# Reordered attention-block steps on VectorE, GpSimd and TensorE, with the output-consumed and gate-free handshakes moved onto a shared completion semaphore

A Trainium2 kernel in raw Bass, reviewed for correctness before it was run.

## The reference

~~~python
import math
import jax, jax.numpy as jnp
from jax import lax
import numpy as np
D_MODEL = 1024
BATCH = 1
SEQ = 1024
DEPTH = 2
CHUNK = 64
Q_BLOCK = 128
HEAD_DIM = 64
N_FOX_HEADS = D_MODEL // HEAD_DIM
FOX_WIDTH = N_FOX_HEADS * HEAD_DIM
N_DIFF_HEADS = D_MODEL // (2 * HEAD_DIM)
DIFF_QK_WIDTH = N_DIFF_HEADS * HEAD_DIM
DIFF_V_DIM = 2 * HEAD_DIM
DIFF_WIDTH = N_DIFF_HEADS * DIFF_V_DIM
N_A_LAYERS = DEPTH // 2
N_B_LAYERS = DEPTH - N_A_LAYERS
NUM_BUCKETS = 32
MAX_DISTANCE = 128
RMS_EPS = 1e-6
NEG_INF = -1e30
kernel_name = "yoco_fox_diffattn_hybrid"
def _rms_norm(t, g):
    tf = t.astype(jnp.float32)
    y = tf * lax.rsqrt(jnp.mean(tf * tf, axis=-1, keepdims=True) + RMS_EPS)
    return (y * g.astype(jnp.float32)).astype(t.dtype)
def _split_heads(t, n_heads, dim):
    b, s, _ = t.shape
    return t.reshape(b, s, n_heads, dim).transpose(0, 2, 1, 3)
def _to_blocks(t):
    b, h, s = t.shape[:3]
    nblk = s // Q_BLOCK
    t = t.reshape((b, h, nblk, Q_BLOCK) + t.shape[3:])
    return jnp.moveaxis(t, 2, 0)
def _merge_blocks(o):
    nblk, b, h, qb, dh = o.shape
    return o.transpose(1, 0, 3, 2, 4).reshape(b, nblk * qb, h * dh)
def _t5_bucket(rel):
    half = NUM_BUCKETS // 2
    max_exact = half // 2
    ret = jnp.where(rel > 0, half, 0)
    n = jnp.abs(rel)
    n_f = jnp.maximum(n, 1).astype(jnp.float32)
    large = max_exact + (jnp.log(n_f / max_exact) / math.log(MAX_DISTANCE / max_exact)
                         * (half - max_exact)).astype(jnp.int32)
    large = jnp.minimum(large, half - 1)
    return ret + jnp.where(n < max_exact, n, large)
def _fox_layer(h, g_norm, w_in, b_f, g_q, g_k, w_out):
    b, s, _ = h.shape
    u = _rms_norm(h, g_norm)
    proj = jnp.einsum('bsd,de->bse', u, w_in)
    q, k, v, gate, f_logit = jnp.split(
        proj, [FOX_WIDTH, 2 * FOX_WIDTH, 3 * FOX_WIDTH, 4 * FOX_WIDTH], axis=-1)
    q = _rms_norm(_split_heads(q, N_FOX_HEADS, HEAD_DIM), g_q)
    k = _rms_norm(_split_heads(k, N_FOX_HEADS, HEAD_DIM), g_k)
    v = _split_heads(v, N_FOX_HEADS, HEAD_DIM)
    log_f = jax.nn.log_sigmoid((f_logit + b_f).astype(jnp.float32))
    c = jnp.cumsum(log_f, axis=1).transpose(0, 2, 1)
    key_pos = jnp.arange(s)
    scale = HEAD_DIM ** -0.5
    nblk = s // Q_BLOCK
    def block(args):
        qb, cb, i = args
        qpos = i * Q_BLOCK + jnp.arange(Q_BLOCK)
        sc = jnp.einsum('bhqd,bhkd->bhqk', qb, k).astype(jnp.float32) * scale
        sc = sc + cb[..., :, None] - c[..., None, :]
        sc = jnp.where(key_pos[None, :] <= qpos[:, None], sc, NEG_INF)
        p = jax.nn.softmax(sc, axis=-1)
        return jnp.einsum('bhqk,bhkd->bhqd', p.astype(v.dtype), v)
    o = lax.map(block, (_to_blocks(q), _to_blocks(c), jnp.arange(nblk)))
    o = _merge_blocks(o) * jax.nn.silu(gate)
    return h + jnp.einsum('bse,ed->bsd', o, w_out)
def _shared_kv(h, g_norm, w_kv, g_k):
    u = _rms_norm(h, g_norm)
    kv = jnp.einsum('bsd,de->bse', u, w_kv)
    k1, k2, v = jnp.split(kv, [DIFF_QK_WIDTH, 2 * DIFF_QK_WIDTH], axis=-1)
    k1 = _rms_norm(_split_heads(k1, N_DIFF_HEADS, HEAD_DIM), g_k[0])
    k2 = _rms_norm(_split_heads(k2, N_DIFF_HEADS, HEAD_DIM), g_k[1])
    v = _split_heads(v, N_DIFF_HEADS, DIFF_V_DIM)
    return k1, k2, v
def _diff_layer(h, k1, k2, v, rel_bias, g_norm, w_in, g_q, lam_q1, lam_k1,
                lam_q2, lam_k2, g_sub, w_out, lambda_init):
    b, s, _ = h.shape
    u = _rms_norm(h, g_norm)
    proj = jnp.einsum('bsd,de->bse', u, w_in)
    q1, q2, gate = jnp.split(proj, [DIFF_QK_WIDTH, 2 * DIFF_QK_WIDTH], axis=-1)
    q1 = _rms_norm(_split_heads(q1, N_DIFF_HEADS, HEAD_DIM), g_q[0])
    q2 = _rms_norm(_split_heads(q2, N_DIFF_HEADS, HEAD_DIM), g_q[1])
    lam = (jnp.exp(jnp.sum(lam_q1.astype(jnp.float32) * lam_k1.astype(jnp.float32)))
           - jnp.exp(jnp.sum(lam_q2.astype(jnp.float32) * lam_k2.astype(jnp.float32)))
           + lambda_init)
    key_pos = jnp.arange(s)
    scale = HEAD_DIM ** -0.5
    nblk = s // Q_BLOCK
    def block(args):
        q1b, q2b, i = args
        qpos = i * Q_BLOCK + jnp.arange(Q_BLOCK)
        bucket = _t5_bucket(key_pos[None, :] - qpos[:, None])
        bias = rel_bias[bucket].astype(jnp.float32).transpose(2, 3, 0, 1)
        mask = (key_pos[None, :] // CHUNK) <= (qpos[:, None] // CHUNK)
        s1 = jnp.einsum('bhqd,bhkd->bhqk', q1b, k1).astype(jnp.float32) * scale + bias[0]
        s2 = jnp.einsum('bhqd,bhkd->bhqk', q2b, k2).astype(jnp.float32) * scale + bias[1]
        p = (jax.nn.softmax(jnp.where(mask, s1, NEG_INF), axis=-1)
             - lam * jax.nn.softmax(jnp.where(mask, s2, NEG_INF), axis=-1))
        return jnp.einsum('bhqk,bhkv->bhqv', p.astype(v.dtype), v)
    o = lax.map(block, (_to_blocks(q1), _to_blocks(q2), jnp.arange(nblk)))
    o = _rms_norm(o, g_sub) * (1.0 - lambda_init)
    o = _merge_blocks(o) * jax.nn.silu(gate)
    return h + jnp.einsum('bse,ed->bsd', o, w_out)
def setup_inputs(seed: int = 0) -> dict:
    key = jax.random.key(seed)
    ks = jax.random.split(key, 24)
    f32 = jnp.float32
    D = D_MODEL
    a_in_cols = 4 * FOX_WIDTH + N_FOX_HEADS
    b_in_cols = 2 * DIFF_QK_WIDTH + DIFF_WIDTH
    kv_cols = 2 * DIFF_QK_WIDTH + DIFF_WIDTH
    def nrm(k, shape, scale):
        return jax.random.normal(k, shape, f32) * scale
    def gain(k, shape):
        return 1.0 + 0.05 * jax.random.normal(k, shape, f32)
    return {
        "x": jax.random.normal(ks[0], (BATCH, SEQ, D), f32),
        "a_norm": gain(ks[1], (N_A_LAYERS, D)),
        "a_w_in": nrm(ks[2], (N_A_LAYERS, D, a_in_cols), D ** -0.5),
        "a_b_f": jax.random.uniform(ks[3], (N_A_LAYERS, N_FOX_HEADS), f32, 1.0, 4.0),
        "a_q_norm": gain(ks[4], (N_A_LAYERS, HEAD_DIM)),
        "a_k_norm": gain(ks[5], (N_A_LAYERS, HEAD_DIM)),
        "a_w_out": nrm(ks[6], (N_A_LAYERS, FOX_WIDTH, D), FOX_WIDTH ** -0.5),
        "kv_norm": gain(ks[7], (D,)),
        "kv_w": nrm(ks[8], (D, kv_cols), D ** -0.5),
        "kv_k_norm": gain(ks[9], (2, HEAD_DIM)),
        "rel_bias": nrm(ks[10], (NUM_BUCKETS, 2, N_DIFF_HEADS), 0.5),
        "b_norm": gain(ks[11], (N_B_LAYERS, D)),
        "b_w_in": nrm(ks[12], (N_B_LAYERS, D, b_in_cols), D ** -0.5),
        "b_q_norm": gain(ks[13], (N_B_LAYERS, 2, HEAD_DIM)),
        "b_lam_q1": nrm(ks[14], (N_B_LAYERS, HEAD_DIM), 0.1),
        "b_lam_k1": nrm(ks[15], (N_B_LAYERS, HEAD_DIM), 0.1),
        "b_lam_q2": nrm(ks[16], (N_B_LAYERS, HEAD_DIM), 0.1),
        "b_lam_k2": nrm(ks[17], (N_B_LAYERS, HEAD_DIM), 0.1),
        "b_sub_norm": gain(ks[18], (N_B_LAYERS, DIFF_V_DIM)),
        "b_w_out": nrm(ks[19], (N_B_LAYERS, DIFF_WIDTH, D), DIFF_WIDTH ** -0.5),
    }
def reference(x, a_norm, a_w_in, a_b_f, a_q_norm, a_k_norm, a_w_out, kv_norm, kv_w,
              kv_k_norm, rel_bias, b_norm, b_w_in, b_q_norm, b_lam_q1, b_lam_k1,
              b_lam_q2, b_lam_k2, b_sub_norm, b_w_out):
    h = x
    k1 = k2 = v = None
    for layer in range(DEPTH):
        if layer < N_A_LAYERS:
            h = _fox_layer(h, a_norm[layer], a_w_in[layer], a_b_f[layer],
                           a_q_norm[layer], a_k_norm[layer], a_w_out[layer])
            if layer == N_A_LAYERS - 1:
                k1, k2, v = _shared_kv(h, kv_norm, kv_w, kv_k_norm)
        else:
            j = layer - N_A_LAYERS
            lambda_init = 0.8 - 0.6 * math.exp(-0.3 * layer)
            h = _diff_layer(h, k1, k2, v, rel_bias, b_norm[j], b_w_in[j], b_q_norm[j],
                            b_lam_q1[j], b_lam_k1[j], b_lam_q2[j], b_lam_k2[j],
                            b_sub_norm[j], b_w_out[j], lambda_init)
    return h
_drawn_inputs = setup_inputs
def setup_inputs(seed=0):
    import zlib
    import numpy as np
    out = dict(_drawn_inputs(seed))
    spreads = {}
    factors = {'a_q_norm': 6.064,
     'a_k_norm': 5.214,
     'kv_k_norm': 2.72,
     'b_q_norm': 3.099,
     'b_lam_q1': 8.0,
     'b_sub_norm': 3.406}
    for name, (base, spread) in spreads.items():
        noise = np.random.default_rng([zlib.crc32(name.encode()), seed]).standard_normal(out[name].shape)
        drawn = base * np.exp(spread * noise) if base else spread * noise
        out[name] = __import__('jax').numpy.asarray(drawn.astype(out[name].dtype))
    for name, factor in factors.items():
        out[name] = (out[name] * factor).astype(out[name].dtype)
    return out
~~~

## The kernel before

This version passed the check below.

Parts that the change does not touch are left out, as marked.

~~~python
import math
from contextlib import ExitStack
import concourse.bass as bass
from concourse import mybir
P = 128
SEQ = 1024
D_MODEL = 1024
HEAD_DIM = 64
N_FOX_HEADS = D_MODEL // HEAD_DIM
N_DIFF_HEADS = D_MODEL // (2 * HEAD_DIM)
PAIRS = D_MODEL // (2 * HEAD_DIM)
TILES = SEQ // P
K_TILES = D_MODEL // P
CHUNK = 64
NUM_BUCKETS = 32
BANK = 512
OUT_CHUNKS = D_MODEL // BANK
CHUNKS_PER_LAYER = PAIRS + OUT_CHUNKS
RMS_EPS = 1e-6
NEG_INF = -1e30
SCALE = HEAD_DIM ** -0.5
LAMBDA_INIT = 0.8 - 0.6 * math.exp(-0.3)
BAND_LEN = 3 * P
REL_LEN = 2 * BAND_LEN
Q_COL, GATE_COL, K_COL, V_COL = 0, P, 2 * P, 3 * P
PAIR_LOADS = (4, 6)
BIAS_LOADS = (2, 6)
FREE = 1
SPLIT_EARLY = 6
RES_SLOTS = 2
F32 = mybir.dt.float32
F32R = mybir.dt.float32r
BF16 = mybir.dt.bfloat16
ALU = mybir.AluOpType
ACT = mybir.ActivationFunctionType
AX_X = mybir.AxisListType.X
def score_chunks(step):
    return 1 if step < BANK // P else 2
def banks_before(step):
    return sum(score_chunks(s) for s in range(step))
BANKS_PER_PAIR = banks_before(TILES)
# ... lines 42 to 64 left out
def encoder(nc, x, a_norm, a_w_in, a_b_f, a_q_norm, a_k_norm, a_w_out, kv_norm, kv_w,
# ... lines 66 to 68 left out
    def sb(name, shape, dt=F32):
        return ctx.enter_context(nc.sbuf_tensor(name, shape, dt))
    def sem(name):
        return ctx.enter_context(nc.semaphore(name))
    def ps(name, shape, dt=F32):
        return ctx.enter_context(nc.psum_tensor(name, shape, dt))
    x_rows = x.rearrange("b (t p) d -> (b t) p d", p=P)
    out_rows = out.rearrange("b (t p) d -> (b t) p d", p=P)
    hidden = nc.dram_tensor("hidden", [TILES, P, D_MODEL], F32).ap()
    decay_dram = nc.dram_tensor("decay_dram", [N_FOX_HEADS, SEQ], F32).ap()
    far_dram = nc.dram_tensor("far_dram", [2 * N_DIFF_HEADS, REL_LEN], F32).ap()
    band_dram = nc.dram_tensor("band_dram", [2 * N_DIFF_HEADS, P * BAND_LEN], F32).ap()
    with ctx:
# ... lines 82 to 220 left out
        def chunk_no(layer, chunk):
            return chunk + CHUNKS_PER_LAYER * layer
        def block_no(layer, pair, step):
            return TILES * (pair + PAIRS * layer) + step
        def bank_no(layer, pair, uses):
            return BANKS_PER_PAIR * (pair + PAIRS * layer) + uses
        def loads_until(layer, chunk):
            before = 16 * layer * (PAIR_LOADS[0] * PAIRS + OUT_CHUNKS)
            if isinstance(chunk, int) and chunk >= PAIRS:
                return before + 16 * (PAIR_LOADS[layer] * PAIRS + chunk - PAIRS + 1)
            return before + 16 * PAIR_LOADS[layer] * (chunk + 1)
        def over_pairs(eng, body):
            with eng.Fori(0, PAIRS // 2 - 1) as turn:
                for parity in range(2):
                    body(turn * 2 + parity, parity, True)
            body(PAIRS - 2, 0, True)
            body(PAIRS - 1, 1, False)
        def finished(pair, step, has_next):
            if step <= 1:
                return pair, TILES - 2 + step
            return (pair + 1, step - 2) if has_next else None
        def values_part(layer, parity, t, h):
            both = v_parts[:, parity, t, :]
            if layer:
                return both[:, h * P:(h + 1) * P]
            return both.rearrange("p (m h d) -> p m h d", m=2, h=2)[:, :, h, :]
        def value_columns(layer, bank):
            cols = bank[:, V_COL:V_COL + P]
            return cols if layer else cols.rearrange("p (m d) -> p m d", m=2)
        out_both = out_ps[:, 0:2 * P].rearrange("p (m q) -> p m q", m=2)
        out_parts = out_ps[:, :].rearrange("p (m h q) -> p m h q", m=2, h=2)
        block = ctx.enter_context(nc.Block())
        @block.sync
        def _(sp):
# ... lines 255 to 275 left out
            def load_bias(layer, pair):
                if not (layer == 0 and isinstance(pair, int) and pair == 0):
                    for m in range(2):
                        sp.wait_ge(scores_read[m], FREE + bank_no(layer, pair, 0))
                for m in range(2):
                    if layer == 0:
# ... lines 282 to 298 left out
            def store_rows(layer, n):
                half, t = divmod(n, TILES)
                sp.wait_ge(proj_read, tile_no(layer, PAIRS, n) + 1)
                target = (out_rows if layer else hidden)[t][:, half * BANK:(half + 1) * BANK]
                sp.dma_start(target, rows[:, t, half * BANK:(half + 1) * BANK]).then_inc(rows_stored, 16)
# ... lines 304 to 316 left out
            for n, v in enumerate((b_lam_q1, b_lam_k1, b_lam_q2, b_lam_k2)):
                sp.dma_start(lam_vec[:, n, :], v[0:1, :].broadcast_to([P, HEAD_DIM])).then_inc(consts_loaded, 16)
            sp.dma_start(forget_bias[:, :], a_b_f[0].rearrange("(h o) -> h o", o=1)).then_inc(consts_loaded, 16)
            sp.dma_start(rel_table[:, :], rel_bias.rearrange("b m h -> b (m h)")).then_inc(consts_loaded, 16)
# ... lines 321 to 356 left out
        def _(pool):
            def scale_weights(layer, chunk, k_tiles):
                pool.wait_ge(weights_loaded, loads_until(layer, chunk))
                for kt in k_tiles:
# ... lines 361 to 365 left out
                    else:
                        w = w.rearrange("p (g n) -> p g n", g=2)
                        gain = w_gain[:, 1:3, kt:kt + 1].broadcast_to([P, 2, BANK // 2])
                    nc.gpsimd.tensor_tensor(w, w, gain, ALU.mult).then_inc(weights_scaled, 1)
            def row_inverse_rms(layer, t):
                n = TILES * layer + t
                pool.wait_ge(x_sq_ready, n + 1)
                nc.gpsimd.tensor_scalar(x_mean[:, t:t + 1], x_sq[:, t:t + 1], 1.0 / D_MODEL, RMS_EPS,
                                        ALU.mult, ALU.add).then_inc(x_mean_ready, 1)
                pool.wait_ge(x_mean_ready, n + 1)
                nc.gpsimd.tensor_tensor(x_inv[:, t:t + 1], x_mean[:, t:t + 1], neg_half[:, 0:1],
                                        ALU.pow).then_inc(x_inv_ready, 1)
            def inverse_rms(n):
# ... lines 379 to 381 left out
                nc.gpsimd.tensor_tensor(inv_rms[:, :], mean_sq[:, :], neg_half[:, :], ALU.pow).then_inc(inv_rms_ready, 1)
            def inverse_sub_rms(n):
                pool.wait_ge(sub_sq_ready, n + 1)
                nc.gpsimd.tensor_tensor(sub_mean[:, :], sub_sq[:, :], sub_eps[:, :], ALU.add).then_inc(sub_mean_ready, 1)
# ... lines 386 to 404 left out
            for layer in range(2):
# ... lines 406 to 414 left out
                scale_weights(layer, 1, range(K_TILES))
                if layer == 1:
                    for m in range(2):
                        pool.wait_ge(scores_read[m], FREE + bank_no(1, 0, 0))
                    nc.gpsimd.memset(score_bias[0:CHUNK, :, SEQ - CHUNK:SEQ], NEG_INF).then_inc(mask_done, 1)
                else:
                    pool.wait_ge(out_gain_ready, 2)
                def body(pair, parity, has_next):
                    for step in range(TILES):
                        if finished(pair, step, has_next):
                            tile = finished(pair, step, has_next)
                            inverse_rms(block_no(layer, *tile))
                        if 3 <= step < 7:
                            scale_weights(layer, pair + 2, range(2 * step - 6, 2 * step - 4))
                        if layer == 1:
                            inverse_sub_rms(TILES * pair + step)
                over_pairs(pool, body)
        @block.tensor
        def _(pe):
            def project(layer, chunk, t):
                n = tile_no(layer, chunk, t)
                if not (isinstance(n, int) and n < 2):
                    pe.wait_ge(proj_read, n - 1)
                for kt in range(K_TILES):
                    if t == 0:
                        pe.wait_ge(weights_lo, K_TILES * chunk_no(layer, chunk) + kt + 1)
                    for i, (a, w) in enumerate(((act_hi, w_hi), (act_hi, w_lo), (act_lo, w_hi))):
                        mm = nc.tensor.matmul(proj_ps[t % 2][:, :], a[:, kt, t * P:(t + 1) * P], w[:, kt, :],
# ... lines 443 to 447 left out
                    yield
            def run(pieces, n=K_TILES):
                for _ in range(n):
                    next(pieces, None)
            def turn_x(layer, t):
                n = TILES * layer + t
                pe.wait_ge(x_normed, n + 1)
                x_strided = probs[:, t % 2, :].rearrange("p (f k) -> p k f", k=K_TILES)
                for b in range(2):
                    if n >= 1:
                        pe.wait_ge(xT_hi[b], n)
                        pe.wait_ge(xT_lo[b], n)
                    for i in range(4):
                        mm = nc.tensor.transpose(pT_ps[b][:, i * P:(i + 1) * P], x_strided[:, 4 * b + i, :],
                                                 ident[:, :])
                    mm.then_inc(xT_ready[b], 1)
            def turn_qk(layer, pair, t):
                n = block_no(layer, pair, t)
                pe.wait_ge(proj_read, tile_no(layer, pair, t) + 1)
                if not (isinstance(n, int) and n == 0):
                    pe.wait_ge(qkT_lo_ready, n)
                for i in range(2):
                    mm = nc.tensor.transpose(turn_ps[:, i, :], qk_normed[:, i, :], ident[:, :])
                mm.then_inc(qkT_ready, 1)
            def turn_out(layer, t, g):
                n = 2 * (TILES * layer + t) + g
                pe.wait_ge(rows_ready, block_no(layer, PAIRS - 1, t) + 1)
                if t == 0 and g == 0:
                    pe.wait_ge(qkT_lo_ready, block_no(layer, PAIRS, 0))
                if n:
                    pe.wait_ge(oT_lo, n)
                for i in range(4):
                    mm = nc.tensor.transpose(turn_ps[:, i, :], rows[:, t, (4 * g + i) * P:(4 * g + i + 1) * P],
                                             ident[:, :])
                mm.then_inc(oT_ready, 1)
            def project_out(layer, half, t):
                if half == 0:
                    pe.wait_ge(oT_lo, 2 * (TILES * layer + t) + 2)
                return project(layer, PAIRS + half, t)
            def forget_gates():
                pe.wait_ge(wf_lo_ready, K_TILES)
                pe.wait_ge(wf_padded, 2)
                for b in range(2):
                    pe.wait_ge(xT_lo[b], TILES)
                for c in range(2):
                    for kt in range(K_TILES):
# ... lines 494 to 497 left out
            def scores(layer, pair, parity, step, c):
                if c == 0:
                    pe.wait_ge(qkT_lo_ready, block_no(layer, pair, step) + 1)
                width = min(BANK, (step + 1) * P - c * BANK)
                for m in range(2):
                    pe.wait_ge(scores_read[m], FREE + bank_no(layer, pair, banks_before(step) + c))
                diagonal = layer == 0 and c == score_chunks(step) - 1
                for i, (a, b) in enumerate(((q_hi, k_hi), (q_hi, k_lo), (q_lo, k_hi))):
# ... lines 506 to 515 left out
                                         start=False, stop=True).then_inc(scores_ready[m], 1)
            def turn_probs(layer, pair, step, c, blocks, before):
                for m in range(2):
                    if c == 0:
                        pe.wait_ge(probs_ready[m], block_no(layer, pair, step) + 1)
                    pe.wait_ge(pT_lo_ready[m], FREE + bank_no(layer, pair, before))
                    for i, kb in enumerate(blocks):
                        mm = nc.tensor.transpose(pT_ps[m][:, i * P:(i + 1) * P], probs[:, m, kb * P:(kb + 1) * P],
                                                 ident[:, :])
                    mm.then_inc(pT_ready[m], 1)
            def times_values(layer, pair, parity, step, c, blocks, before):
                if c == 0:
                    pe.wait_ge(out_read, FREE + block_no(layer, pair, step))
                for m in range(2):
                    pe.wait_ge(pT_lo_ready[m], FREE + bank_no(layer, pair, before) + 1)
                for i, kb in enumerate(blocks):
                    queries = slice(i * P, (i + 1) * P)
                    first, last = kb == 0, kb == step
                    if layer == 0:
                        for m in range(2):
                            mm = nc.tensor.matmul(out_parts[:, m, :, :], v_parts[:, parity, kb, m * P:(m + 1) * P],
                                                  pT_parts[:, m, :, queries],
                                                  start=(first and m == 0), stop=(last and m == 1))
                    else:
                        for i, (v, part) in enumerate(((0, 0), (0, 1), (1, 0))):
# ... lines 541 to 544 left out
            def turn_values(layer, pair, step):
                pe.wait_ge(outT_ready, block_no(layer, pair, step) + 1)
                for m in range(2):
                    if layer == 0:
# ... lines 549 to 552 left out
                mm.then_inc(out_turned, 1)
            pe.wait_ge(consts_loaded, 16 * 16)
            for n in range(2):
                nc.tensor.matmul(score_ps[n][0:2 * N_DIFF_HEADS, 0:BAND_LEN], rel_table[:, :],
                                 onehot[:, n * BAND_LEN:(n + 1) * BAND_LEN], start=True, stop=True
                                 ).then_inc(rel_ready, 1)
            pe.sem_inc(pT_used, FREE)
            pe.wait_ge(ident_done, 5)
            for layer in range(2):
                for what, t in (second_schedule() if layer else first_schedule()):
                    if what == "turn":
                        turn_x(layer, t)
                    elif what == "project":
                        for b in range(2):
                            pe.wait_ge(xT_lo[b], TILES * layer + t + 1)
                        run(project(layer, 0, t))
                    elif what == "qk":
# ... lines 570 to 574 left out
                for b in range(2):
                    pe.wait_ge(xT_lo[b], TILES * (layer + 1))
                if layer == 0:
                    pe.wait_ge(forget_step, 2)
                scores(layer, 0, 0, 0, 0)
                def body(pair, parity, has_next):
                    for step in range(TILES):
                        if step == 0:
                            pieces = project(layer, pair, TILES - 1)
                        elif has_next:
                            pieces = project(layer, pair + 1, step - 1)
                        elif step >= 3:
                            pieces = project_out(layer, 0, step - 3)
                        else:
                            pieces = iter(())
                        todo = units(step)
                        run(pieces, 1)
                        if score_chunks(step) == 2:
                            scores(layer, pair, parity, step, 1)
                        if step >= 1:
                            turn_values(layer, pair, step - 1)
                        run(pieces, 4)
                        if not has_next and step >= 2:
                            turn_out(layer, step - 2, 0)
                        turn_probs(layer, pair, step, *todo[0])
                        run(pieces, 2)
                        tile = finished(pair, step, has_next)
                        if tile:
                            turn_qk(layer, *tile)
                        else:
                            turn_out(layer, step - 2, 1)
                        for n, unit in enumerate(todo):
                            if n == len(todo) - 1:
                                if step + 1 < TILES:
                                    scores(layer, pair, parity, step + 1, 0)
                                elif has_next:
                                    scores(layer, pair + 1, 1 - parity, 0, 0)
                            times_values(layer, pair, parity, step, *unit)
# ... lines 613 to 625 left out
        def _(act):
            def split_weights(layer, chunk, k_tiles):
                n = chunk_no(layer, chunk)
                for kt in k_tiles:
                    act.wait_ge(weights_scaled, K_TILES * n + kt + 1)
                    if not (isinstance(n, int) and n == 0):
                        if kt < K_TILES - 1:
                            act.wait_ge(weights_used, (K_TILES - 1) * (n - 1) + kt + 1)
                        else:
                            act.wait_ge(proj_ready, TILES * n)
                    nc.scalar.activation(w_hi[:, kt, :], w_raw[:, kt, :], ACT.Copy).then_inc(weights_hi, 1)
            def row_squares(layer, t):
                n = TILES * layer + t
                if layer == 0:
                    act.wait_ge(x_loaded[t], 16)
                else:
                    act.wait_ge(proj_read, tile_no(0, PAIRS + 1, t) + 1)
                if n >= 2:
                    act.wait_ge(xT_ready[1], n - 1)
                nc.scalar.activation(probs[:, t % 2, :], rows[:, t, :], ACT.Square,
                                     accum_out=x_sq[:, t:t + 1]).then_inc(x_sq_ready, 1)
            def turned_x(layer, t):
                for b in range(2):
                    act.wait_ge(xT_ready[b], TILES * layer + t + 1)
                    nc.scalar.activation(act_hi[:, 4 * b:4 * b + 4, t * P:(t + 1) * P],
                                         pT_ps[b][:, :].rearrange("p (k n) -> p k n", k=4), ACT.Copy
                                         ).then_inc(xT_hi[b], 1)
            def tile_parts(layer, pair, parity, t):
                n = tile_no(layer, pair, t)
                bank = proj_ps[t % 2]
                act.wait_ge(proj_ready, n + 1)
                if not (isinstance(n, int) and n == 0):
                    act.wait_ge(proj_read, n)
                both = bank[:, :].rearrange("p (a w c) -> p a w c", a=2, w=2)[:, :, 0, :]
                nc.scalar.activation(squares[:, :, :], both, ACT.Square).then_inc(squares_ready, 1)
                nc.scalar.activation(values_part(layer, parity, t, 0), value_columns(layer, bank), ACT.Copy)
                nc.scalar.activation(gate[:, t, :], bank[:, GATE_COL:GATE_COL + P], ACT.Tanh, scale=0.5
                                     ).then_inc(tanh_ready, 1)
            def turned_qk(layer, pair, parity, t):
                act.wait_ge(qkT_ready, block_no(layer, pair, t) + 1)
                nc.scalar.activation(q_hi[:, t * P:(t + 1) * P], turn_ps[:, 0, :], ACT.Copy,
                                     scale=qk_gain[:, layer:layer + 1])
                nc.scalar.activation(k_hi[:, parity, t * P:(t + 1) * P], turn_ps[:, 1, :], ACT.Copy
                                     ).then_inc(qkT_hi_ready, 1)
            def turned_out(layer, t, g):
                act.wait_ge(oT_ready, 2 * (TILES * layer + t) + g + 1)
                nc.scalar.activation(act_hi[:, 4 * g:4 * g + 4, t * P:(t + 1) * P], turn_ps[:, :, :], ACT.Copy
                                     ).then_inc(oT_hi, 1)
            def turned_probs(layer, pair, c, blocks, before):
                width = len(blocks) * P
                act.wait_ge(pT_used, FREE + bank_no(layer, pair, before))
                for m in range(2):
                    act.wait_ge(pT_ready[m], bank_no(layer, pair, before) + 1)
                    nc.scalar.activation(pT_parts[:, m, 0, 0:width], pT_ps[m][:, 0:width], ACT.Copy
                                         ).then_inc(pT_hi_ready[m], 1)
            def forget_gates():
                act.wait_ge(forget_step, 3)
                nc.scalar.activation(forget_exp, forget_exp, ACT.Exp).then_inc(forget_act, 1)
                act.wait_ge(forget_act, 1)
                nc.scalar.activation(forget_log, forget_exp, ACT.Ln, bias=1.0).then_inc(forget_act, 1)
            for ready in pT_hi_ready:
                act.sem_inc(ready, FREE)
            for layer in range(2):
                for what, t in (second_schedule() if layer else first_schedule()):
                    if what == "norm":
# ... lines 691 to 693 left out
                        if layer == 0 and t == 4:
                            act.wait_ge(lam_step, 2)
                            nc.scalar.activation(lam_exp, lam_dot, ACT.Exp).then_inc(lam_exp_ready, 1)
                            act.wait_ge(ident_done, 5)
                            for part in (wf_hi, wf_lo):
                                zeros = ident[:, N_FOX_HEADS:].unsqueeze(1).broadcast_to(
                                    [P, K_TILES, P - N_FOX_HEADS])
                                nc.scalar.activation(part[:, :, N_FOX_HEADS:], zeros, ACT.Copy, scale=0.0
                                                     ).then_inc(wf_padded, 1)
                            act.wait_ge(wf_loaded, 16)
                            for kt in range(K_TILES):
                                nc.scalar.activation(wf_hi[:, kt, 0:N_FOX_HEADS], wf_raw[:, kt, :], ACT.Copy,
# ... lines 706 to 710 left out
                    elif what == "qk":
                        if layer == 0 and t == 0:
                            act.wait_ge(out_gain_ready, 2)
                        turned_qk(layer, 0, 0, t)
                    elif what == "forget":
# ... lines 716 to 720 left out
                def body(pair, parity, has_next):
                    for step in range(TILES):
# ... lines 723 to 726 left out
                        for m in range(2):
                            act.wait_ge(neg_max_ready, block_no(layer, pair, step) + 1)
                            row = probs[:, m, 0:(step + 1) * P]
                            nc.scalar.activation(row, row, ACT.Exp, bias=neg_max[:, m:m + 1],
# ... lines 731 to 743 left out
                        if layer == 1:
                            act.wait_ge(pT_used, FREE + bank_no(1, pair, banks_before(step) + score_chunks(step)))
                            act.wait_ge(out_turned, block_no(1, pair, step))
                            nc.scalar.activation(outT[:, :, :], out_both, ACT.Copy).then_inc(outT_ready, 1)
# ... lines 748 to 753 left out
        def _(dve):
# ... lines 755 to 759 left out
            def normed_x(layer, t):
                dve.wait_ge(x_inv_ready, TILES * layer + t + 1)
                nc.vector.tensor_scalar(probs[:, t % 2, :], rows[:, t, :], x_inv[:, t:t + 1], None,
                                        ALU.mult).then_inc(x_normed, 1)
            def turned_x(layer, t):
                for b in range(2):
# ... lines 766 to 770 left out
            def tile_parts(layer, pair, parity, t):
# ... lines 772 to 783 left out
                for a in range(2):
                    ins = nc.vector.tensor_tensor(
                        qk_normed[:, a, :].rearrange("p (m d) -> p m d", m=2), both[:, a, 0, :, :],
                        inv_rms[:, 2 * a:2 * a + 2].unsqueeze(2).broadcast_to([P, 2, HEAD_DIM]), ALU.mult)
                ins.then_inc(proj_read, 1)
            def turned_qk(layer, pair, parity, t):
                dve.wait_ge(qkT_hi_ready, block_no(layer, pair, t) + 1)
                nc.vector.scalar_tensor_tensor(
                    out=q_lo[:, t * P:(t + 1) * P], in0=turn_ps[:, 0, :], scalar=qk_gain[:, layer:layer + 1],
# ... lines 793 to 801 left out
            def add_residual(layer, half, t):
                n = TILES * half + t
                dve.wait_ge(proj_ready, tile_no(layer, PAIRS + half, t) + 1)
                loads = OUT_CHUNKS * TILES // RES_SLOTS * layer + n // RES_SLOTS + 1
                dve.wait_ge(res_loaded[n % RES_SLOTS], 16 * loads)
# ... lines 807 to 823 left out
            def negated_max(layer, pair, step):
                chunks = score_chunks(step)
                for m in range(2):
                    dve.wait_ge(scores_read[m], FREE + bank_no(layer, pair, banks_before(step) + chunks))
                nc.vector.tensor_reduce(neg_max[:, :], row_max[:, :, 0:chunks], AX_X, ALU.max,
                                        negate=True).then_inc(neg_max_ready, 1)
            def turned_probs(layer, pair, c, blocks, before):
                width = len(blocks) * P
                for m in range(2):
                    dve.wait_ge(pT_hi_ready[m], FREE + bank_no(layer, pair, before) + 1)
                    nc.vector.tensor_tensor(pT_parts[:, m, 1, 0:width], pT_ps[m][:, 0:width],
                                            as_f32(pT_parts[:, m, 0, 0:width]), ALU.subtract
                                            ).then_inc(pT_lo_ready[m], 1)
            def add_parts(layer, pair, step):
                dve.wait_ge(probs_ready[1], block_no(layer, pair, step) + 1)
                nc.vector.reciprocal(row_inv[:, :], row_sum[:, :]).then_inc(row_inv_ready, 1)
                if layer == 0:
                    dve.wait_ge(pT_used, FREE + bank_no(layer, pair, banks_before(step) + score_chunks(step)))
                    nc.vector.tensor_reduce(outT[:, :, :], out_parts.rearrange("p m h q -> p m q h"), AX_X,
                                            ALU.add).then_inc(outT_ready, 1)
            def fox_output(pair, step):
                n = block_no(0, pair, step)
                dve.wait_ge(out_turned, n + 1)
                dve.wait_ge(row_inv_ready, n + 1)
                for m in range(2):
                    nc.vector.scalar_tensor_tensor(
                        out=rows[:, step, bass.ds(pair * P + HEAD_DIM * m, HEAD_DIM)],
                        in0=out_ps[:, m * HEAD_DIM:(m + 1) * HEAD_DIM], scalar=row_inv[:, m:m + 1],
                        in1=gate[:, step, HEAD_DIM * m:HEAD_DIM * (m + 1)], op0=ALU.mult, op1=ALU.mult
                        ).then_inc(rows_ready if m == 0 else out_read, 1)
            def diff_output(pair, step):
                n = block_no(1, pair, step)
                k = TILES * pair + step
                dve.wait_ge(row_inv_ready, n + 1)
                nc.vector.tensor_tensor(inv_lambda[:, :], row_inv[:, 1:2], neg_lambda[:, :], ALU.mult
                                        ).then_inc(inv_lambda_ready, 1)
                dve.wait_ge(out_turned, n + 1)
                nc.vector.tensor_scalar(head_work[:, 0, :], out_ps[:, 0:P], row_inv[:, 0:1], None,
                                        ALU.mult).then_inc(inv_lambda_ready, 1)
                dve.wait_ge(inv_lambda_ready, 2 * k + 2)
                nc.vector.scalar_tensor_tensor(
                    out=head_mix[:, :], in0=out_ps[:, P:2 * P], scalar=inv_lambda[:, 0:1],
                    in1=head_work[:, 0, :], op0=ALU.mult, op1=ALU.add).then_inc(out_read, 1)
                dve.wait_ge(out_read, FREE + n + 1)
                nc.vector.tensor_tensor_reduce(
                    out=head_work[:, 1, :], in0=head_mix[:, :], in1=head_mix[:, :], scale=1.0,
                    scalar=0.0, op0=ALU.mult, op1=ALU.add, accum_out=sub_sq[:, 0:1]).then_inc(sub_sq_ready, 1)
            def diff_normed(pair, step):
                dve.wait_ge(sub_inv_ready, TILES * pair + step + 1)
                nc.vector.scalar_tensor_tensor(
                    out=rows[:, step, bass.ds(pair * P, P)], in0=head_mix[:, :],
                    scalar=sub_inv[:, 0:1], in1=gate[:, step, :], op0=ALU.mult, op1=ALU.mult
                    ).then_inc(rows_ready, 1)
            def constants():
                dve.wait_ge(consts_loaded, 16 * 16)
                nc.vector.memset(out_gain[:, 0:1], 0.5)
                nc.vector.tensor_scalar(out_gain[:, 1:2], raw_gain[:, 4:5],
                                        0.5 * (1.0 - LAMBDA_INIT) * math.sqrt(P), None, ALU.mult)
                for layer in range(2):
                    nc.vector.scalar_tensor_tensor(
                        out=qk_gain[:, layer:layer + 1], in0=raw_gain[:, 2 * layer:2 * layer + 1],
                        scalar=SCALE * HEAD_DIM, in1=raw_gain[:, 2 * layer + 1:2 * layer + 2],
                        op0=ALU.mult, op1=ALU.mult).then_inc(out_gain_ready, 1)
                for n in range(2):
                    nc.vector.tensor_tensor_reduce(
# ... lines 889 to 908 left out
            def forget_gates():
# ... lines 910 to 914 left out
                dve.wait_ge(forget_step, 2)
                nc.vector.scalar_tensor_tensor(out=forget_exp, in0=forget_z, scalar=-1.0, in1=forget_z,
                                               op0=ALU.mult, op1=ALU.min).then_inc(forget_step, 1)
            def decay_sums():
                dve.wait_ge(forget_act, 2)
                nc.vector.scalar_tensor_tensor(out=forget_z, in0=forget_z, scalar=0.0, in1=forget_log, op0=ALU.min,
                                               op1=ALU.subtract).then_inc(forget_step, 1)
                dve.wait_ge(forget_step, 4)
                nc.vector.tensor_tensor_scan(decay, forget_ones, forget_z, 0.0, ALU.mult, ALU.subtract
                                             ).then_inc(forget_step, 1)
            for ready in (*scores_read, *pT_lo_ready, out_read):
                dve.sem_inc(ready, FREE)
            for layer in range(2):
                for what, t in (second_schedule() if layer else first_schedule()):
                    if what == "norm":
                        normed_x(layer, t)
                        if layer == 0 and t == 1:
                            split_weights(0, 0, range(K_TILES))
                        if layer == 0 and t == 3:
                            constants()
                        if layer == 0 and t == 4:
                            forget_weights()
                    elif what == "turn":
                        turned_x(layer, t)
                    elif what == "parts":
# ... lines 940 to 948 left out
                    if layer == 0 and (what, t) == ("qk", 3):
                        decay_sums()
                if layer == 1:
                    dve.wait_ge(rows_stored, 16 * OUT_CHUNKS * TILES)
                    dve.wait_ge(mask_done, 1)
                biased_scores(layer, 0, 0, 0)
                output = diff_output if layer else fox_output
                def body(pair, parity, has_next):
                    for step in range(TILES):
                        if score_chunks(step) == 2:
                            biased_scores(layer, pair, step, 1)
                        negated_max(layer, pair, step)
                        if step >= 1:
                            output(pair, step - 1)
                        done = finished(pair, step, has_next)
                        done_parity = parity if step <= 1 else 1 - parity
                        if done:
                            tile_parts(layer, done[0], done_parity, done[1])
                        elif step >= 4:
                            add_residual(layer, 0, step - 4)
                        if layer == 1 and step >= 1:
                            diff_normed(pair, step - 1)
                        if step == 0:
                            split_weights(layer, pair + 1, range(SPLIT_EARLY))
                        if not has_next and step >= 2:
                            turned_out(layer, step - 2, 0)
                        for n, unit in enumerate(units(step)):
                            turned_probs(layer, pair, *unit)
                            if n == 0 and done:
                                turned_qk(layer, done[0], done_parity, done[1])
                            elif n == 0:
                                turned_out(layer, step - 2, 1)
                        if step == 0:
                            split_weights(layer, pair + 1, range(SPLIT_EARLY, K_TILES))
                        if step + 1 < TILES:
                            biased_scores(layer, pair, step + 1, 0)
                        elif has_next:
                            biased_scores(layer, pair + 1, 0, 0)
                        add_parts(layer, pair, step)
                    output(pair, TILES - 1)
                    if layer == 1:
# ... lines 990 to 1013 left out
_INS = ["x", "a_norm", "a_w_in", "a_b_f", "a_q_norm", "a_k_norm", "a_w_out", "kv_norm", "kv_w", "kv_k_norm",
        "rel_bias", "b_norm", "b_w_in", "b_q_norm", "b_lam_q1", "b_lam_k1", "b_lam_q2", "b_lam_k2",
        "b_sub_norm", "b_w_out"]
def kernel(**inputs):
# ... lines 1018 to 1023 left out
    args = [nc.dram_tensor(name, a.shape, mybir.dt.from_np(a.dtype), kind="ExternalInput").ap()
            for name, a in arrays.items()]
    result = nc.dram_tensor("out_dram", (1, SEQ, D_MODEL), F32, kind="ExternalOutput").ap()
# ... lines 1027 to 1030 left out
~~~

## The change

The change lets VectorE finish the next tile's projection parts before it handles the previous block's output, so TensorE can run two more projection slices before it turns the values back. In the fox layer one `rows_ready` increment per block now means both that the row is written and that `out_ps` is free. `out_read` counts only the differential layer. Since `proj_read` no longer implies that the previous output is finished, ScalarE waits explicitly before overwriting a gate tile and VectorE waits before overwriting `row_inv`. GpSimd's sub-norm work is moved to match the new VectorE order.

~~~diff
--- before.py
+++ after.py
@@ -25,8 +25,9 @@
 Q_COL, GATE_COL, K_COL, V_COL = 0, P, 2 * P, 3 * P
 PAIR_LOADS = (4, 6)
 BIAS_LOADS = (2, 6)
 FREE = 1
+GATES_FREE = TILES
 SPLIT_EARLY = 6
 RES_SLOTS = 2
 F32 = mybir.dt.float32
 F32R = mybir.dt.float32r
@@ -238,8 +239,13 @@
         def finished(pair, step, has_next):
             if step <= 1:
                 return pair, TILES - 2 + step
             return (pair + 1, step - 2) if has_next else None
+        def wait_out_read(eng, layer, pair, step):
+            if layer == 0:
+                eng.wait_ge(rows_ready, GATES_FREE + block_no(0, pair, step))
+            else:
+                eng.wait_ge(out_read, FREE + TILES * pair + step)
         def values_part(layer, parity, t, h):
             both = v_parts[:, parity, t, :]
             if layer:
                 return both[:, h * P:(h + 1) * P]
@@ -423,12 +429,14 @@
                     for step in range(TILES):
                         if finished(pair, step, has_next):
                             tile = finished(pair, step, has_next)
                             inverse_rms(block_no(layer, *tile))
+                        if layer == 1 and step >= 1:
+                            inverse_sub_rms(TILES * pair + step - 1)
                         if 3 <= step < 7:
                             scale_weights(layer, pair + 2, range(2 * step - 6, 2 * step - 4))
-                        if layer == 1:
-                            inverse_sub_rms(TILES * pair + step)
+                    if layer == 1:
+                        inverse_sub_rms(TILES * pair + TILES - 1)
                 over_pairs(pool, body)
         @block.tensor
         def _(pe):
             def project(layer, chunk, t):
@@ -470,9 +478,9 @@
                     mm = nc.tensor.transpose(turn_ps[:, i, :], qk_normed[:, i, :], ident[:, :])
                 mm.then_inc(qkT_ready, 1)
             def turn_out(layer, t, g):
                 n = 2 * (TILES * layer + t) + g
-                pe.wait_ge(rows_ready, block_no(layer, PAIRS - 1, t) + 1)
+                pe.wait_ge(rows_ready, GATES_FREE + block_no(layer, PAIRS - 1, t) + 1)
                 if t == 0 and g == 0:
                     pe.wait_ge(qkT_lo_ready, block_no(layer, PAIRS, 0))
                 if n:
                     pe.wait_ge(oT_lo, n)
@@ -524,9 +532,9 @@
                                                  ident[:, :])
                     mm.then_inc(pT_ready[m], 1)
             def times_values(layer, pair, parity, step, c, blocks, before):
                 if c == 0:
-                    pe.wait_ge(out_read, FREE + block_no(layer, pair, step))
+                    wait_out_read(pe, layer, pair, step)
                 for m in range(2):
                     pe.wait_ge(pT_lo_ready[m], FREE + bank_no(layer, pair, before) + 1)
                 for i, kb in enumerate(blocks):
                     queries = slice(i * P, (i + 1) * P)
@@ -590,15 +598,16 @@
                         todo = units(step)
                         run(pieces, 1)
                         if score_chunks(step) == 2:
                             scores(layer, pair, parity, step, 1)
+                        run(pieces, 2)
                         if step >= 1:
                             turn_values(layer, pair, step - 1)
-                        run(pieces, 4)
+                        run(pieces, 2)
                         if not has_next and step >= 2:
                             turn_out(layer, step - 2, 0)
                         turn_probs(layer, pair, step, *todo[0])
-                        run(pieces, 2)
+                        run(pieces, 3 if step >= 4 else 2)
                         tile = finished(pair, step, has_next)
                         if tile:
                             turn_qk(layer, *tile)
                         else:
@@ -658,8 +667,9 @@
                     act.wait_ge(proj_read, n)
                 both = bank[:, :].rearrange("p (a w c) -> p a w c", a=2, w=2)[:, :, 0, :]
                 nc.scalar.activation(squares[:, :, :], both, ACT.Square).then_inc(squares_ready, 1)
                 nc.scalar.activation(values_part(layer, parity, t, 0), value_columns(layer, bank), ACT.Copy)
+                act.wait_ge(rows_ready, GATES_FREE + block_no(layer, pair, t) - TILES + 1)
                 nc.scalar.activation(gate[:, t, :], bank[:, GATE_COL:GATE_COL + P], ACT.Tanh, scale=0.5
                                      ).then_inc(tanh_ready, 1)
             def turned_qk(layer, pair, parity, t):
                 act.wait_ge(qkT_ready, block_no(layer, pair, t) + 1)
@@ -835,8 +845,9 @@
                                             as_f32(pT_parts[:, m, 0, 0:width]), ALU.subtract
                                             ).then_inc(pT_lo_ready[m], 1)
             def add_parts(layer, pair, step):
                 dve.wait_ge(probs_ready[1], block_no(layer, pair, step) + 1)
+                wait_out_read(dve, layer, pair, step)
                 nc.vector.reciprocal(row_inv[:, :], row_sum[:, :]).then_inc(row_inv_ready, 1)
                 if layer == 0:
                     dve.wait_ge(pT_used, FREE + bank_no(layer, pair, banks_before(step) + score_chunks(step)))
                     nc.vector.tensor_reduce(outT[:, :, :], out_parts.rearrange("p m h q -> p m q h"), AX_X,
@@ -845,13 +856,13 @@
                 n = block_no(0, pair, step)
                 dve.wait_ge(out_turned, n + 1)
                 dve.wait_ge(row_inv_ready, n + 1)
                 for m in range(2):
-                    nc.vector.scalar_tensor_tensor(
+                    ins = nc.vector.scalar_tensor_tensor(
                         out=rows[:, step, bass.ds(pair * P + HEAD_DIM * m, HEAD_DIM)],
                         in0=out_ps[:, m * HEAD_DIM:(m + 1) * HEAD_DIM], scalar=row_inv[:, m:m + 1],
-                        in1=gate[:, step, HEAD_DIM * m:HEAD_DIM * (m + 1)], op0=ALU.mult, op1=ALU.mult
-                        ).then_inc(rows_ready if m == 0 else out_read, 1)
+                        in1=gate[:, step, HEAD_DIM * m:HEAD_DIM * (m + 1)], op0=ALU.mult, op1=ALU.mult)
+                ins.then_inc(rows_ready, 1)
             def diff_output(pair, step):
                 n = block_no(1, pair, step)
                 k = TILES * pair + step
                 dve.wait_ge(row_inv_ready, n + 1)
@@ -863,9 +874,9 @@
                 dve.wait_ge(inv_lambda_ready, 2 * k + 2)
                 nc.vector.scalar_tensor_tensor(
                     out=head_mix[:, :], in0=out_ps[:, P:2 * P], scalar=inv_lambda[:, 0:1],
                     in1=head_work[:, 0, :], op0=ALU.mult, op1=ALU.add).then_inc(out_read, 1)
-                dve.wait_ge(out_read, FREE + n + 1)
+                dve.wait_ge(out_read, FREE + k + 1)
                 nc.vector.tensor_tensor_reduce(
                     out=head_work[:, 1, :], in0=head_mix[:, :], in1=head_mix[:, :], scale=1.0,
                     scalar=0.0, op0=ALU.mult, op1=ALU.add, accum_out=sub_sq[:, 0:1]).then_inc(sub_sq_ready, 1)
             def diff_normed(pair, step):
@@ -923,8 +934,9 @@
                 nc.vector.tensor_tensor_scan(decay, forget_ones, forget_z, 0.0, ALU.mult, ALU.subtract
                                              ).then_inc(forget_step, 1)
             for ready in (*scores_read, *pT_lo_ready, out_read):
                 dve.sem_inc(ready, FREE)
+            dve.sem_inc(rows_ready, GATES_FREE)
             for layer in range(2):
                 for what, t in (second_schedule() if layer else first_schedule()):
                     if what == "norm":
                         normed_x(layer, t)
@@ -957,24 +969,24 @@
                     for step in range(TILES):
                         if score_chunks(step) == 2:
                             biased_scores(layer, pair, step, 1)
                         negated_max(layer, pair, step)
-                        if step >= 1:
-                            output(pair, step - 1)
                         done = finished(pair, step, has_next)
                         done_parity = parity if step <= 1 else 1 - parity
                         if done:
                             tile_parts(layer, done[0], done_parity, done[1])
                         elif step >= 4:
                             add_residual(layer, 0, step - 4)
-                        if layer == 1 and step >= 1:
-                            diff_normed(pair, step - 1)
+                        if step >= 1:
+                            output(pair, step - 1)
                         if step == 0:
                             split_weights(layer, pair + 1, range(SPLIT_EARLY))
                         if not has_next and step >= 2:
                             turned_out(layer, step - 2, 0)
                         for n, unit in enumerate(units(step)):
                             turned_probs(layer, pair, *unit)
+                            if n == 0 and layer == 1 and step >= 1:
+                                diff_normed(pair, step - 1)
                             if n == 0 and done:
                                 turned_qk(layer, done[0], done_parity, done[1])
                             elif n == 0:
                                 turned_out(layer, step - 2, 1)
~~~

## The check

The check is the build for the chip, then a run in the instruction-level simulator with its race detector on. The run must end, and the outputs must be finite and agree with the reference within bounds. The ways it can end:

A. it passes
B. a data race: two accesses to the same memory (SBUF, PSUM or DRAM) that nothing orders, a PSUM bank conflict among them
C. a semaphore race: a wait that different increments can meet, or an increment or clear that is not ordered with a wait and can change what the wait sees
D. deadlock or hang: instructions wait on each other for ever, whether the build finds the cycle, the simulator stops, or the run times out
E. NaN or inf turns up in an output or on the way
F. wrong values: finite, but they differ from the reference by more than the check allows
G. a read of memory that was never written or still holds another tile's data, or an access out of bounds
H. the build refuses the kernel: no space, an operand or instruction that the hardware rules do not allow, or a check of the builder such as low-precision accumulation
I. the chip stops the program with an error

## The review, before the run

**Gate tile, the riskiest buffer.** ScalarE writes `gate[:, t, :]` with Tanh. VectorE finishes it in `tile_parts`, and `fox_output` or `diff_normed` reads it.
- In layer 0, with `output` now after `tile_parts`, `proj_read` no longer covers the old reader of tiles 0 to 6.
- The new wait is `GATES_FREE + block_no(layer, pair, t) - TILES + 1`. With block number n it asks for n+1, which is 8 preloaded plus n-7 outputs, so block n-8 (same tile, previous pair) has finished.
- Layer 0, pair 0 asks for 1 to 8, met by `dve.sem_inc(rows_ready, GATES_FREE)`.
- Layer 1, pair 0 asks for 65+t; layer 0 leaves 72.
- Trip order: at step s ≥ 2 the tile is (pair+1, s-2), whose old gate is read in VectorE step s-1. Tile 6 at step 0 needs the previous pair's step 7. Tile 7 at step 1 needs the previous pair's closing `output`, plus in layer 1 the closing `diff_normed`, which sits in an omitted tail. No wait looks forward.

**`rows_ready` counts.** There is one increment per block: the second `fox_output` instruction in layer 0, `diff_normed` in layer 1. VectorE is the only incrementer, so no wait has two possible sources. `turn_out` adds the same 8. Signalling only on the second half relies on in-order completion, as the passing `tile_parts` already does with `ins.then_inc(proj_read, 1)`.

**`out_ps`.** In layer 0, `times_values` for block n waits for 8+n, so block n-1 has been read. In layer 1 it waits for `FREE + TILES * pair + step`, and `diff_output` waits for `FREE + k + 1`; both count from zero in that layer. The first layer-1 wait (1) is met at once. TensorE must already have passed layer 0's `turn_out` for tile 7, which needs 8+63+1 = 72, so the last fox read is ordered before it.

**`row_inv`.** `add_parts` rewrites it after `wait_out_read(dve, ...)`. In layer 0 that covers both fox reads. In layer 1 it covers `head_mix`, which itself waited on `inv_lambda_ready` at 2k+2. The matching `output` always precedes this wait on VectorE, so it cannot block itself.

**`head_mix`, `sub_sq`, `sub_inv`.** `diff_normed(k-1)` is issued before the reciprocal of block k. The next `diff_output` waits on `row_inv_ready` for that reciprocal, so `head_mix` is not overwritten early. `sub_sq` is rewritten only after `sub_inv_ready` for the preceding block.

**GpSimd order.** VectorE at step s now needs `inverse_rms(s)` and then `inverse_sub_rms(s-1)`; GpSimd issues them in that order. Steps 1 to 7 plus the call after the loop give 8 per pair, 64 in total. `scale_weights` depends on loads, not on later VectorE work.

**TensorE order.** Ahead of the loop over `units`, the pieces are 1+2+2+2 for steps 0 to 3 and 1+2+2+3 afterwards, out of 8. Extra `next(pieces, None)` calls are harmless.
- At step 0, five pieces still precede `turn_probs` and seven precede `turn_qk`, so the `weights_used` chain behind `SPLIT_EARLY` is unchanged.
- At step 1 the three slices before `turn_values` need `weights_lo` from VectorE step 0.
- A projection needs `proj_read` only from the previous step's `tile_parts` or `add_residual`.

**Last pair.** `add_residual(step - 4)` uses a projection finished at TensorE step-1. `turn_out(step - 2)` uses a row finished at VectorE step-1, including layer 1 with `diff_normed` after the first `turned_probs`. No cycle found.

**PSUM.** Projection accumulation keeps its own bank. Moving its slices around `turn_values` mixes no accumulation group, and no new reader pair shares a bank.

**Shapes and numerics.** No operand shape, dtype or formula changes. The register expressions add and subtract constants as existing waits do, and never go below 1.

The place that deserves least trust is the new ScalarE gate wait together with the VectorE reorder. Any omitted line that still used `out_read` across both layers would also hurt.

A 0.87, B 0.04, C 0.01, D 0.05, E 0.005, F 0.015, G 0.005, H 0.005, I 0.00.

Forecast: A.

## The result

The version passed the check.

## An earlier try

An earlier version of this change deadlocked:

~~~text
DeadlockException: Deadlock detected!
simulate(): machine quiescent with 13 timeline(s) still parked — deadlock:
  core 0 I-11994: parked on SemWait { wait: SyncWait { sync_type: semaphore, id: 147, ant_name: Some("inv_rms_ready"), wait_mode: sem_ge_reg, wait_value: None, wait_reg: Some("DVE_tmp_11986") }, receive_overhead_ns: 7 }
  core 0 I-11995: parked on DeviceAcquire { device: Engine { engine: DVE, component: WAIT_STAGE }, role: OTHER, parts: DeviceParts { mask: 65535, mode: 0 } }
  core 0 I-11997: parked on DeviceAcquire { device: Engine { engine: DVE, component: WAIT_STAGE }, role: OTHER, parts: DeviceParts { mask: 65535, mode: 0 } }
  core 0 I-11999: parked on DeviceAcquire { device: Engine { engine: DVE, component: WAIT_STAGE }, role: OTHER, parts: DeviceParts { mask: 65535, mode: 0 } }
  core 0 I-13784: parked on DeviceAcquire { device: Engine { engine: DVE, component: WAIT_STAGE }, role: OTHER, parts: DeviceParts { mask: 65535, mode: 0 } }
  core 0 I-272: parked on SemWait { wait: SyncWait { sync_type: semaphore, id: 155, ant_name: Some("scores_read0"), wait_mode: sem_ge_reg, wait_value: None, wait_reg: Some("SP_tmp_269") }, receive_overhead_ns: 0 }
[cut]
~~~

From that version to this one:

~~~diff
--- before.py
+++ after.py
@@ -424,22 +424,24 @@
                         pool.wait_ge(scores_read[m], FREE + bank_no(1, 0, 0))
                     nc.gpsimd.memset(score_bias[0:CHUNK, :, SEQ - CHUNK:SEQ], NEG_INF).then_inc(mask_done, 1)
                 else:
                     pool.wait_ge(out_gain_ready, 2)
                 def body(pair, parity, has_next):
                     for step in range(TILES):
                         if finished(pair, step, has_next):
                             tile = finished(pair, step, has_next)
                             inverse_rms(block_no(layer, *tile))
+                        if layer == 1 and step >= 1:
+                            inverse_sub_rms(TILES * pair + step - 1)
                         if 3 <= step < 7:
                             scale_weights(layer, pair + 2, range(2 * step - 6, 2 * step - 4))
-                        if layer == 1:
-                            inverse_sub_rms(TILES * pair + step)
+                    if layer == 1:
+                        inverse_sub_rms(TILES * pair + TILES - 1)
                 over_pairs(pool, body)
         @block.tensor
         def _(pe):
             def project(layer, chunk, t):
                 n = tile_no(layer, chunk, t)
                 if not (isinstance(n, int) and n < 2):
                     pe.wait_ge(proj_read, n - 1)
                 for kt in range(K_TILES):
                     if t == 0:
~~~

## Which parts matter

Each of these was run through the same check:

- the change without its part at lines 427 to 528 (from `if 3 <= step < 7:`) of the kernel before: deadlocked ("DeadlockException: Deadlock detected! / simulate(): machine quiescent with 8 timeline(s) still parked — deadlock: /   core 0 I-10213: parked on SemWait { wait: SyncWait { sync_type: semaphore, id: 166, ant_name: Some("pT_used"), wait_mode: sem_ge_reg, wait_value: None, wait_reg: Some("DVE_tmp_10164") }, receive_overhead_ns: 7 }")
- the change without its part at lines 662 to 853 (from `nc.scalar.activation(gate[:, t, :], bank[:, GATE_COL:GATE_COL + P], AC`) of the kernel before: failed with a data race ("RaceCondition: Single-core race (core 0) / WRITE(row_inv) without proper synchronization with prior op READ(row_inv) which is DVE instruction #137, but this WRITE is only synchronized with DVE instructions through #136. / Prior Instruction I-10186 : DVE TensorScalarPtr out=[dt.float32@rows_set:R[DVE_tmp_10184][[8192, 128], [1, 64]]] in=[dt.float32@out_ps_set:[[512, 128], [1, 64]], dt.float32@row_inv_set:[[2, 128], [1, 1]], dt.float32@gate_set:[[1024, 128], [1, 64]]] op0=AluOpType.mult reverse0=False op1=AluOpType.mult reverse1=False apply_transpose=False")

## Why

**GpSimd order decides between passing and hanging.** VectorE step s now runs `tile_parts`, then `output(pair, step - 1)`, then `diff_normed(pair, step - 1)`.

In the earlier try, GpSimd still issued `inverse_sub_rms(TILES * pair + step)` at the end of its own step. Take layer 1, pair 0:
- GpSimd step 0 issues `inverse_rms` for tile 6, then waits in `inverse_sub_rms(0)` for `sub_sq_ready` to reach 1.
- VectorE step 0 has no `output`. Step 1 reaches `tile_parts` for tile 7 first, and that needs an `inverse_rms` that GpSimd issues only in its step 1.
- The `diff_output` that would raise `sub_sq_ready` stands behind that `tile_parts`.

So VectorE waits for GpSimd's step 1 and GpSimd waits for VectorE's `output` of block 0. The log shows VectorE parked on `inv_rms_ready`. The GpSimd line is not in the printed part, so that half comes from the code. This version issues `inverse_rms` for step s, then `inverse_sub_rms(TILES * pair + step - 1)`, then the last one after the loop. That is VectorE's order, with 8 calls per pair.

**Moving the out_ps handshake.** `fox_output` no longer raises `out_read`, so layer 0 must wait on `rows_ready`. In `times_values`, block n waits for 8+n, which is the preload of 8 plus n outputs.

Leaving out lines 427 to 528 restores `FREE + block_no(layer, pair, step)` on `out_read`. At layer 0 block 1 that asks for 2 while the count stays at 1. TensorE stops there, and VectorE comes later to `add_parts` and its `pT_used` wait, the wait the message names. That run also restores the old GpSimd order and `turn_out`'s wait without the 8, but by the code layer 0 hangs at block 1, before either can matter.

The same slip in `diff_output`, keeping `FREE + n + 1`, would ask for 66 at the first layer-1 block, where the count is 2. Not run.

**row_inv.** Before the change, `output` preceded `tile_parts`. In a step with a tile to finish, VectorE's `turned_qk` waits on a chain (`proj_read`, `turn_qk`, `qkT_hi_ready`) that starts at the last instruction of `tile_parts`. That chain therefore also covered the earlier `fox_output` before the reciprocal rewrote `row_inv`.

With `output` moved behind `tile_parts`, the chain stops before both `fox_output` reads. `wait_out_read(dve, layer, pair, step)` closes the gap. The run without lines 662 to 853 reports this pair: a write of `row_inv` against a `fox_output` read at #137, synchronised only through #136. That #136 is the last instruction of `tile_parts` fits the code order but is not printed.

**gate.** Tanh for block n waits for `rows_ready` at n+1, which is 8 plus n-7 outputs, so block n-8 has been read. Without `dve.sem_inc(rows_ready, GATES_FREE)`, the first Tanh would wait for an output that itself needs that gate. Not run.

**What stays open.** The second left-out part bundles the gate wait, the `row_inv` wait and the `fox_output` increment, and the race on `row_inv` came first. No run shows whether the gate wait is needed alone, or whether left-out ScalarE lines order that access anyway. The TensorE slice moves were not tested separately, and no run shows a gain in time.

## On a chip

Nothing shown ran on a chip. The single `rows_ready` increment on the second `fox_output` half relies on VectorE finishing its instructions in order and on increments firing at completion; the Trainium skill's PSUM page describes the VectorE queue as strict FIFO and says engine-attached updates fire on completion. Whether the overlap saves time on hardware rests on nothing shown.

## The review in hindsight

The forecast was right. The deciding step was "VectorE at step s now needs `inverse_rms(s)` and then `inverse_sub_rms(s-1)`; GpSimd issues them in that order", because the earlier try failed on exactly that order. The counts for `rows_ready` and the layer-1 count of `out_read` also hold, and the run without lines 427 to 528 shows what a missed conversion does.

One real gap is that the `row_inv` paragraph showed the new wait to be sufficient and unable to block itself, but did not say what it replaces. Following `proj_read` through `turn_qk` to `turned_qk` would have shown that the old order protected `row_inv` implicitly and that the reorder removes this. The review gave that reasoning for the gate tile only and ranked the gate as the riskiest buffer; the run without both waits and the new `fox_output` increment failed first on `row_inv`.

## What to carry to other kernels

When steps are reordered on one engine, check the issue order of every engine that serves it against the new sequence; an in-order helper that keeps the old sequence can hang the pair, as the earlier try did. List what each completion increment used to cover by program order, since moving an instruction behind the increment silently drops its reads from that cover, as happened to `row_inv`. When a handshake moves to another semaphore, convert every waiter and recount from the real starting value, including what earlier layers no longer add.
